# A change to a kernel

A Trainium2 kernel in Tile. Each change is traced through the code before it is run; then its result is given, and at the end why.

## The inputs

From the reference program:

~~~python
D_MODEL = 1024
BATCH = 1
SEQ = 1024
DEPTH = 1
CONV_DIM = D_MODEL
CONV_KERNEL = 31
SSM_EXPAND = 2
SSM_DIM = SSM_EXPAND * D_MODEL
SSM_HEAD_DIM = 64
SSM_HEADS = SSM_DIM // SSM_HEAD_DIM
SSM_GROUPS = 4
SSM_STATE = 128
SSM_CONV = 4
SSM_CHUNK = 128
SSM_BC = 2 * SSM_GROUPS * SSM_STATE
FFN_DIM = 2816
FFN_CONV = 3
DN_ALPHA = (2 * DEPTH) ** 0.25
DN_BETA = (8 * DEPTH) ** -0.25
LN_EPS = 1e-5
RMS_EPS = 1e-5
IN_SIZES = (2 * CONV_DIM, SSM_DIM, SSM_DIM + SSM_BC, SSM_HEADS, D_MODEL, D_MODEL)
IN_DIM = sum(IN_SIZES)
kernel_name = "hybrid_conformer_ssd_deepnorm"
_drawn_inputs = setup_inputs
def setup_inputs(seed: int = 0) -> dict:
    key = jax.random.key(seed)
    ks = jax.random.split(key, 32)
    f32 = jnp.float32
    nrm = lambda k, shape, s: (jax.random.normal(k, shape, f32) * s).astype(f32)
    gain = lambda k, shape: 1.0 + 0.05 * jax.random.normal(k, shape, f32)
    small = lambda k, shape: 0.02 * jax.random.normal(k, shape, f32)
    dt0 = jnp.exp(jax.random.uniform(ks[12], (DEPTH, SSM_HEADS), f32)
                  * (math.log(0.1) - math.log(0.001)) + math.log(0.001))
    return {
        "x": jax.random.normal(ks[0], (BATCH, SEQ, D_MODEL), f32),
        "ln_in_g": gain(ks[1], (D_MODEL,)),
        "ln_in_b": small(ks[2], (D_MODEL,)),
        "w_in": nrm(ks[3], (DEPTH, D_MODEL, IN_DIM), D_MODEL ** -0.5),
        "conv_dw_w": nrm(ks[4], (DEPTH, CONV_KERNEL, CONV_DIM), CONV_KERNEL ** -0.5),
        "conv_dw_b": small(ks[5], (DEPTH, CONV_DIM)),
        "conv_ln_g": gain(ks[6], (DEPTH, CONV_DIM)),
        "conv_ln_b": small(ks[7], (DEPTH, CONV_DIM)),
        "w_conv_out": nrm(ks[8], (DEPTH, CONV_DIM, D_MODEL), DN_BETA * CONV_DIM ** -0.5),
        "ssm_conv_w": nrm(ks[9], (DEPTH, SSM_CONV, SSM_DIM + SSM_BC), SSM_CONV ** -0.5),
        "ssm_conv_b": small(ks[10], (DEPTH, SSM_DIM + SSM_BC)),
        "ssm_dt_bias": dt0 + jnp.log(-jnp.expm1(-dt0)),
        "ssm_a_log": jnp.log(jax.random.uniform(ks[13], (DEPTH, SSM_HEADS), f32, 1.0, 16.0)),
        "ssm_d": gain(ks[14], (DEPTH, SSM_HEADS)),
        "ssm_norm_w": gain(ks[15], (DEPTH, SSM_DIM)),
        "w_ssm_out": nrm(ks[16], (DEPTH, SSM_DIM, D_MODEL), DN_BETA * SSM_DIM ** -0.5),
        "w_o": nrm(ks[17], (DEPTH, D_MODEL, D_MODEL), DN_BETA * D_MODEL ** -0.5),
        "ln1_g": gain(ks[18], (DEPTH, D_MODEL)),
        "ln1_b": small(ks[19], (DEPTH, D_MODEL)),
        "w_ffn_up": nrm(ks[20], (DEPTH, D_MODEL, 2 * FFN_DIM), DN_BETA * D_MODEL ** -0.5),
        "ffn_dw_w": nrm(ks[21], (DEPTH, FFN_CONV, 2 * FFN_DIM), FFN_CONV ** -0.5),
        "ffn_dw_b": small(ks[22], (DEPTH, 2 * FFN_DIM)),
        "w_ffn_down": nrm(ks[23], (DEPTH, FFN_DIM, D_MODEL), DN_BETA * FFN_DIM ** -0.5),
        "ln2_g": gain(ks[24], (DEPTH, D_MODEL)),
        "ln2_b": small(ks[25], (DEPTH, D_MODEL)),
    }
def setup_inputs(seed=0):
    import zlib
    import numpy as np
    out = dict(_drawn_inputs(seed))
    spreads = {}
    factors = {'ln_in_b': 2.68,
     'conv_dw_b': 8.0,
     'conv_ln_g': 8.0,
     'conv_ln_b': 43.425,
     'ssm_conv_b': 8.0,
     'ssm_d': 8.0,
     'ssm_norm_w': 6.706,
     'ln1_b': 2.833,
     'ffn_dw_b': 8.0,
     'ln2_b': 2.812}
    for name, (base, spread) in spreads.items():
        noise = np.random.default_rng([zlib.crc32(name.encode()), seed]).standard_normal(out[name].shape)
        drawn = base * np.exp(spread * noise) if base else spread * noise
        out[name] = __import__('jax').numpy.asarray(drawn.astype(out[name].dtype))
    for name, factor in factors.items():
        out[name] = (out[name] * factor).astype(out[name].dtype)
    return out
~~~

## The kernel

This version passes the check below. Parts that the changes do not touch are left out, as marked.

~~~python
from contextlib import ExitStack
import concourse.bass as bass
import concourse.tile as tile
from concourse import mybir
from concourse.masks import make_identity, make_lower_triangular, make_upper_triangular
from concourse._compat import with_exitstack
F32 = mybir.dt.float32
F32R = mybir.dt.float32r
AF = mybir.ActivationFunctionType
ALU = mybir.AluOpType
AX = mybir.AxisListType
PSUM = bass.MemoryType.PSUM
DRAM = bass.MemoryType.DRAM
P = 128
D = 1024
T = 1024
HALF = 512
KD = D // P
FF = 2816
NF = FF // P
KC = 31
LEAD = 8
HEADS = 32
GROUPS = 4
HP = 64
ALPHA = 2.0 ** 0.25
EPS = 1e-5
PC_DTB = 0
PC_CW = 1
PC_CB = PC_CW + 8 * KC
PC_LG = PC_CB + 8
PC_LB = PC_LG + 8
PC_SW = PC_LB + 8
PC_SB = PC_SW + 24 * 4
PC_FW = PC_SB + 24
PC_FB = PC_FW + 44 * 3
PC_N = PC_FB + 44
RW_ING, RW_INB, RW_1G, RW_1B, RW_2G, RW_2B = (i * D for i in range(6))
RW_AL = 6 * D
RW_N = RW_AL + HEADS
CT_A, CT_G, CT_X, CT_B, CT_C, CT_DT, CT_GA, CT_GB = 0, 8, 16, 32, 36, 40, 41, 49
CT_N = 57
# ... lines 43 to 57 left out
):
    nc = tc.nc
    V, A, G, TE, SY = nc.vector, nc.scalar, nc.gpsimd, nc.tensor, nc.sync
    def pool(name, bufs=1, **kw):
        return tc.tile_pool(name=name, bufs=bufs, reuse_waits="tile", **kw)
    const = ctx.enter_context(tc.tile_pool(name="const", bufs=1))
    big = ctx.enter_context(tc.tile_pool(name="big", bufs=2))
    wst = ctx.enter_context(tc.tile_pool(name="wst", bufs=3))
    wsp = ctx.enter_context(tc.tile_pool(name="wsp", bufs=3))
    dram = ctx.enter_context(tc.tile_pool(name="scr", bufs=1, space=DRAM))
    pacc = ctx.enter_context(tc.tile_pool(name="pacc", bufs=4, space=PSUM))
    psm = ctx.enter_context(tc.tile_pool(name="psm", bufs=4, space=PSUM))
    n_ps = [0]
    def bank(which):
        n_ps[0] += 1
        pl, tag = (pacc, "acc") if which else (psm, "sm")
        return pl.tile([P, 512], F32, tag=tag, name=f"{tag}{n_ps[0]}")
    ident = const.tile([P, P], F32, name="ident")
    make_identity(nc, ident)
    edge = ctx.enter_context(pool("edge", side="right"))
    edge.tile([P, 56], F32, name="edge")
    mean_stack = ExitStack()
    mean_w = mean_stack.enter_context(pool("mean", side="right")).tile([P, P], F32, name="mean_w")
# ... lines 81 to 83 left out
    upper = statep.tile([P, P], F32, name="upper")
    make_upper_triangular(nc, upper, 1.0, diag=True)
    later = statep.tile([P, P], F32, name="later")
    make_lower_triangular(nc, later, 1.0, diag=False)
    ones = statep.tile([P, P], F32, name="ones")
    V.memset(ones, 1.0)
    eps = const.tile([P, 1], F32, name="eps")
    V.memset(eps, EPS)
    pc = const.tile([P, PC_N + 88], F32, name="pc")
    a_log = statep.tile([P, HEADS], F32, name="a_log")
    nskip = statep.tile([P, 2, 16], F32, name="nskip")
    pick = statep.tile([P, 4, 4], F32, name="pick")
# ... lines 96 to 98 left out
    u_halo = statep.tile([P, 24, 3], F32, name="u_halo")
    G.memset(u_halo, 0.0)
    v_halo = statep.tile([P, 8, KC - 1], F32, name="v_halo")
    G.memset(v_halo, 0.0)
    fold = statep.tile([2 * HEADS, HEADS], F32, name="fold")
    V.tensor_add(fold, ident[: 2 * HEADS, :HEADS], ident[: 2 * HEADS, HEADS : 2 * HEADS])
    states = [statep.tile([P, HALF], F32, name=f"state{g}") for g in range(GROUPS)]
    dts = [statep.tile([P, 4, HEADS], F32, name=n) for n in ("dtv", "wds")]
    edc = statep.tile([P, 2, 4, HEADS], F32, name="edc")
    cums = statep.tile([P, 4, HEADS], F32, name="cums")
    h_scr = [dram.tile([HALF, D], F32, name=f"h_scr{i}") for i in range(2)]
    h1_scr = dram.tile([T, D], F32, name="h1_scr")
    first_scr = [dram.tile([2, P, HALF], F32, name=f"first_scr{j}") for j in range(LEAD)]
    NK = NF // 2
    b11_scr = [dram.tile([P, HALF], F32, name=f"b11_scr{k}") for k in range(NK)]
    b2_scr, t32_scr, t41_scr = (
        [dram.tile([P, T], F32, name=f"{n}_scr{k}") for k in range(NK)] for n in ("b2", "t32", "t41")
    )
    c_scr = [dram.tile([8, P, HALF], F32, name=f"c_scr{i}") for i in range(2)]
    g_scr = [dram.tile([8, P, HALF], F32, name=f"g_scr{i}") for i in range(2)]
    e_scr = [dram.tile([HEADS, HALF], F32, name=f"e_scr{i}") for i in range(2)]
    cum_scr = [dram.tile([GROUPS, 4, 8, P], F32, name=f"cum_scr{i}") for i in range(2)]
    r_scr = [dram.tile([GROUPS, HALF], F32, name=f"r_scr{i}") for i in range(2)]
    y_scr = [dram.tile([8, P, HALF], F32, name=f"y_scr{i}") for i in range(2)]
    def weights(src, name, pl=None, eng=None, bufs=None):
        with tc.high_priority(offset=4000):
            st = wst.tile([P, D], F32, tag="st", name=f"st_{name}")
            SY.dma_start(st, src)
            w = (pl or wsp).tile([P, 2, D], F32R, tag="w", bufs=bufs, name=f"w_{name}")
            A.copy(w[:, 0, :], st)
            (eng or V).tensor_tensor(
                out=w[:, 1, :], in0=st, in1=w[:, 0, :].bitcast(F32), op=ALU.subtract
            )
        return w
    def weights_side_by_side(src, name):
        with tc.high_priority(offset=4000):
            st = wst.tile([P, D], F32, tag="st", name=f"st_{name}")
            SY.dma_start(st, src)
            w = wsp.tile([P, 2, D], F32R, tag="w", name=f"w_{name}")
            sv = st.rearrange("p (k c) -> p k c", k=KD)[:, :, :HEADS]
            wv = w[:, 0, : KD * 2 * HEADS].rearrange("p (k c) -> p k c", k=KD)
            hi, lo = wv[:, :, :HEADS], wv[:, :, HEADS:]
            A.copy(hi, sv)
            V.tensor_tensor(out=lo, in0=sv, in1=hi.bitcast(F32), op=ALU.subtract)
        return wv
    def big_tile(name):
        return big.tile([P, 2, KD, HALF], F32R, tag="big", name=name)
    def mm3(ps, wa, xa, start, stop, more=False):
        TE.matmul(ps, wa(0), xa(0), start=start, stop=False, skip_group_check=more)
        TE.matmul(ps, wa(0), xa(1), start=False, stop=False, skip_group_check=more)
        TE.matmul(ps, wa(1), xa(0), start=False, stop=stop, skip_group_check=more)
    def project(ps, w, xs):
        for k in range(KD):
            mm3(
                ps,
                lambda i: w[:, i, k * P : (k + 1) * P],
                lambda i: xs[:, i, k, :],
                k == 0,
                k == KD - 1,
            )
    def split_to(dst, j, src):
        A.copy(dst[:, 0, j, :], src)
        V.tensor_tensor(
            out=dst[:, 1, j, :], in0=src, in1=dst[:, 0, j, :].bitcast(F32), op=ALU.subtract
        )
    def transpose_to(dst, src, t, k0, n):
        for q in range(0, n, 4):
            pt = bank(0)
            for i in range(4):
                TE.transpose(
                    pt[:, i * P : (i + 1) * P], src[:, (q + i) * P : (q + i + 1) * P], ident
                )
            pv = pt.rearrange("p (k t) -> p k t", k=4)
            hi = dst[:, 0, k0 + q : k0 + q + 4, t * P : (t + 1) * P]
            lo = dst[:, 1, k0 + q : k0 + q + 4, t * P : (t + 1) * P]
            A.copy(hi, pv)
            V.tensor_tensor(out=lo, in0=pv, in1=hi.bitcast(F32), op=ALU.subtract)
    def row(pl, start, n, name, tag=None):
        r = pl.tile([P, n], F32, tag=tag or name, name=name)
        SY.dma_start(r, prow[start : start + n].partition_broadcast(P))
        return r
    def ln_part(pl, t, st, q):
        V.bn_stats(out=st[:, q, :], in_=t[:, q * 512 : (q + 1) * 512])
    def ln_stats(pl, tiles, name, sts=None):
        n = len(tiles)
        mv = pl.tile([P, n, 2], F32, tag="ln_mv", bufs=2, name=f"mv_{name}")
        rs = pl.tile([P, n], F32, tag="ln_rs", bufs=2, name=f"rs_{name}")
        for i, t in enumerate(tiles):
            if sts:
                st = sts[i]
            else:
                st = pl.tile([P, 2, 6], F32, tag="ln_st", bufs=2, name=f"st_{name}{i}")
                for q in range(2):
                    ln_part(pl, t, st, q)
            V.bn_aggr(out=mv[:, i, :], in_=st)
        A.activation(out=rs, in_=mv[:, :, 1], func=AF.Sqrt, bias=eps)
        V.reciprocal(out=rs, in_=rs)
        return mv, rs
    def ln_stats_act(pl, t, name):
        work = pl.tile([P, D], F32, tag="ln_work", name=f"work_{name}")
        mv = pl.tile([P, 1, 2], F32, tag="ln_mv", bufs=2, name=f"mv_{name}")
        rs = pl.tile([P, 1], F32, tag="ln_rs", bufs=2, name=f"rs_{name}")
        mean, var = mv[:, 0, 0:1], mv[:, 0, 1:2]
        A.activation(out=work, in_=t, func=AF.Identity, accum_out=var)
        A.mul(mean, var, -1.0 / D)
        A.activation(out=work, in_=t, func=AF.Square, bias=mean, accum_out=var)
        A.activation(out=rs, in_=var, func=AF.Sqrt, bias=eps, scale=1.0 / D)
        V.reciprocal(out=rs, in_=rs)
        return mv, rs
    def ln_apply(t, mv, rs, i, g, b, op=ALU.subtract):
        V.scalar_tensor_tensor(
            out=t, in0=t, scalar=mv[:, i, 0:1], in1=g, op0=op, op1=ALU.mult
        )
        V.scalar_tensor_tensor(
            out=t, in0=t, scalar=rs[:, i : i + 1], in1=b, op0=ALU.mult, op1=ALU.add
        )
    def ln_in(hh):
        hT = big_tile(f"hT{hh}")
        with pool(f"lnin{hh}", side="right") as pl:
            first = hh == 0
            xts, gb = [], []
            with tc.high_priority(offset=6000):
                for t in range(4):
                    xt = pl.tile([P, D], F32, tag="x", bufs=4, name=f"x{hh}_{t}")
                    r0 = hh * HALF + t * P
                    SY.dma_start(xt, x[r0 : r0 + P, :])
                    xts.append(xt)
                    if first and t == 1:
                        gb = [row(pl, RW_ING, D, "in_g"), row(pl, RW_INB, D, "in_b")]
            if not first:
                gb = [row(pl, RW_ING, D, "in_g"), row(pl, RW_INB, D, "in_b")]
            if first:
                SY.dma_start(pc[:, :PC_N], pcol[:, :PC_N])
                SY.dma_start(a_log, prow[RW_AL : RW_AL + HEADS].partition_broadcast(P))
                SY.dma_start(nskip.rearrange("p i k -> p (i k)"), pcol[:, PC_N:])
            for t, xt in enumerate(xts):
                with tc.high_priority(offset=(6000 - 1000 * (t // 2)) if first else 0):
                    if first and t >= 2:
                        mv, rs = ln_stats_act(pl, xt, f"in{hh}_{t}")
                        ln_apply(xt, mv, rs, 0, *gb, op=ALU.add)
                    else:
                        mv, rs = ln_stats(pl, [xt], f"in{hh}_{t}")
                        ln_apply(xt, mv, rs, 0, *gb)
                    SY.dma_start(h_scr[hh][t * P : (t + 1) * P, :], xt)
                    transpose_to(hT, xt, t, 0, KD)
        return hT
    def time_steps(pl, hh, ps):
        n2 = 2 * HEADS
        dtc = pl.tile([n2, HALF], F32, tag="yo", bufs=2, name=f"dtc{hh}")
        A.activation(
            out=dtc, in_=ps[:n2, :], func=AF.Identity, bias=pc[:n2, PC_DTB : PC_DTB + 1]
        )
        pt = bank(0)
        for c in range(4):
            TE.matmul(
                pt[:, c * HEADS : (c + 1) * HEADS],
                dtc[:, c * P : (c + 1) * P],
                fold,
                start=True,
                stop=True,
            )
        n = 4 * HEADS
        dtv, wds = (d.rearrange("p c h -> p (c h)") for d in dts)
        work = pl.tile([P, 8 * P], F32, tag="m", bufs=2, name=f"sp{hh}")
        v, s, s2, q, a = (work[:, i * n : (i + 1) * n] for i in range(5))
        ea = work[:, 5 * n : 6 * n + HEADS]
        e = ea[:, :n]
        V.tensor_scalar_mul(ea[:, n:], a_log, -1.0)
        V.tensor_copy(v, pt[:, :n])
        A.activation(out=e, in_=v, func=AF.Abs)
        A.activation(out=ea, in_=ea, func=AF.Exp, scale=-1.0)
        V.tensor_scalar_add(s, e, 2.0)
        V.reciprocal(out=s, in_=s)
# ... lines 272 to 280 left out
        V.scalar_tensor_tensor(out=q, in0=q, scalar=1.0, in1=s, op0=ALU.add, op1=ALU.mult)
        V.tensor_scalar_max(v, v, 0.0)
        V.scalar_tensor_tensor(out=dtv, in0=q, scalar=2.0, in1=v, op0=ALU.mult, op1=ALU.add)
        V.scalar_tensor_tensor(
            out=a.rearrange("p (c h) -> p c h", c=4),
            in0=dts[0],
            scalar=-1.0,
            in1=ea[:, n:].unsqueeze(1).to_broadcast([P, 4, HEADS]),
            op0=ALU.mult,
            op1=ALU.mult,
        )
        pa = bank(0)
        for c in range(4):
            TE.matmul(
                pa[:HEADS, c * P : (c + 1) * P],
                a[:, c * HEADS : (c + 1) * HEADS],
                upper,
                start=True,
                stop=True,
            )
        eh = pl.tile([HEADS, HALF], F32, tag="yo", bufs=2, name=f"sp_eh{hh}")
        cum = pl.tile([HEADS, HALF], F32, tag="xsd", name=f"sp_cum{hh}")
        A.activation(out=eh, in_=pa[:HEADS], func=AF.Exp)
        V.tensor_copy(cum, pa[:HEADS])
        for g in range(GROUPS):
            G.dma_start(
# ... lines 307 to 309 left out
        G.dma_start(e_scr[hh], eh)
        pc_t = bank(0)
        for c in range(4):
            TE.matmul(
                pc_t[:, c * HEADS : (c + 1) * HEADS],
                cum[:, c * P : (c + 1) * P],
                ident[:HEADS, :HEADS],
                start=True,
                stop=True,
            )
        V.tensor_copy(cums.rearrange("p c h -> p (c h)"), pc_t[:, :n])
        pe = bank(0)
        for i, m in enumerate((later, ones)):
            TE.matmul(pe[:, i * n : (i + 1) * n], m, a, start=True, stop=True)
        ev = edc.rearrange("p i c h -> p (i c h)")
        A.activation(out=ev, in_=pe[:, : 2 * n], func=AF.Exp)
        V.tensor_mul(wds, dtv, edc[:, 0].rearrange("p c h -> p (c h)"))
    def column(hh, hT, ct):
        ps = bank(1)
        project(ps, weights(wcol[ct], f"c{hh}_{ct}"), hT)
        return ps
    def first_columns(hh, hT, cts):
        wd = weights_side_by_side(wcol[cts[0]], f"c{hh}_{cts[0]}")
        ws = [weights(wcol[ct], f"c{hh}_{ct}", eng=None if hh else G) for ct in cts[1:]]
        pss = [bank(1) for _ in cts]
        for q in range(2):
            ts = slice(q * 256, (q + 1) * 256)
            for j in range(2):
                for k in range(KD):
                    TE.matmul(
                        pss[0][: 2 * HEADS, ts],
                        wd[:, k, :],
                        hT[:, j, k, ts],
                        start=j == 0 and k == 0,
                        stop=j == 1 and k == KD - 1,
                    )
            for w, ps in zip(ws, pss[1:]):
                for n, (i, j) in enumerate(((0, 0), (1, 0), (0, 1))):
                    for k in range(KD):
                        TE.matmul(
                            ps[:, ts],
                            w[:, i, k * P : (k + 1) * P],
                            hT[:, j, k, ts],
                            start=n == 0 and k == 0,
                            stop=n == 2 and k == KD - 1,
                        )
        return pss
    def conv4(pl, hh, ps, j):
        u = pl.tile([P, HALF + 3], F32, tag="u", bufs=3, name=f"u{hh}_{j}")
        o = pl.tile([P, HALF], F32, tag="xbc", bufs=12, name=f"xbc{hh}_{j}")
        wc = PC_SW + j * 4
        A.copy(u[:, 3:], ps)
        A.copy(u[:, :3], u_halo[:, j, :])
        A.activation(out=o, in_=ps, func=AF.Identity, scale=pc[:, wc + 3 : wc + 4])
        for k in range(3):
            V.scalar_tensor_tensor(
                out=o,
                in0=u[:, k : k + HALF],
                scalar=pc[:, wc + k : wc + k + 1],
                in1=o,
                op0=ALU.mult,
                op1=ALU.add,
            )
        if hh == 0:
            A.copy(u_halo[:, j, :], u[:, HALF : HALF + 3])
        A.activation(out=o, in_=o, func=AF.Silu, bias=pc[:, PC_SB + j : PC_SB + j + 1])
        return o
    def glu(pl, hh, hT, i):
        pa, pg = bank(1), bank(1)
        wa = weights(wcol[CT_A + i], f"ga{hh}_{i}")
        project(pa, wa, hT)
        wg = weights(wcol[CT_G + i], f"gg{hh}_{i}")
        project(pg, wg, hT)
        v = pl.tile([P, HALF + KC - 1], F32, tag="v", bufs=4, name=f"v{hh}_{i}")
        s = pl.tile([P, HALF], F32, tag="sig", name=f"sig{hh}_{i}")
        A.activation(out=s, in_=pg, func=AF.Sigmoid)
        A.copy(v[:, : KC - 1], v_halo[:, i, :])
        V.tensor_mul(v[:, KC - 1 :], pa, s)
        if hh == 0:
            A.copy(v_halo[:, i, :], v[:, HALF:])
        return v
    def conv31(pl, hh, vs):
        accs = {}
        for i, v in vs:
            wc = PC_CW + i * KC
            c = pl.tile([P, HALF], F32, tag="c", bufs=2, name=f"c{hh}_{i}")
# ... lines 396 to 414 left out
        for i, _ in vs:
            SY.dma_start(c_scr[hh][i], accs[i])
    def z_gate(pl, hh, hT, g):
        zs = []
        for i in range(0, 4, 2):
            pss = [bank(1) for _ in range(2)]
            for k, ps in enumerate(pss):
                project(ps, weights(wz[4 * g + i + k], f"z{hh}_{g}_{i + k}"), hT)
            for k, ps in enumerate(pss):
                z = pl.tile([P, HALF], F32, tag="zs", bufs=5, name=f"zs{hh}_{g}_{i + k}")
                A.activation(out=z, in_=ps, func=AF.Silu)
                zs.append(z)
        return zs
    def ssd_group(pl, hh, g, xT, BT, CT, gate):
        S = states[g]
        h8 = slice(8 * g, 8 * g + 8)
        acc = pl.tile([P, 4, HALF], F32, tag="ys", name=f"ys{hh}_{g}")
        ev = e_scr[hh].rearrange("(g i j) t -> g j i t", j=2, i=4)
        for j in range(2):
            G.dma_start(acc[j * HP : (j + 1) * HP], ev[g, j].partition_broadcast(HP))
        def heads(t):
            return t.rearrange("p (h q) -> p h q", h=8)
        def per_head(t):
            return t.unsqueeze(2).to_broadcast([P, 8, HP])
        def by_tile(t):
            return t.rearrange("p (i t) -> p i t", i=4)
        for c in range(4):
# ... lines 442 to 449 left out
            if not last:
                TE.transpose(pb[:, :P], BT[:, cs], ident)
                bt = pl.tile([P, P], F32, tag="bt", name=f"bt{nm}")
                A.copy(bt, pb[:, :P])
            TE.matmul(pb[:, P : 2 * P], BT[:, cs], CT[:, cs], start=True, stop=True)
            m = pl.tile([P, 8, P], F32, tag="m", bufs=2, name=f"m{nm}")
# ... lines 456 to 466 left out
            cbm = pl.tile([P, P], F32, tag="cbm", name=f"cbm{nm}")
            V.tensor_mul(cbm, pb[:, P : 2 * P], upper)
            xs = pl.tile([P, HALF], F32, tag="xs", name=f"xs{nm}")
# ... lines 470 to 472 left out
            if not last:
                xsd = pl.tile([P, HALF], F32, tag="xsd", name=f"xsd{nm}")
# ... lines 475 to 477 left out
            V.tensor_tensor(out=m, in0=m, in1=cbm.unsqueeze(1).to_broadcast([P, 8, P]), op=ALU.mult)
            if not first:
                po = bank(0)
                for i in range(4):
                    ts = slice(i * P, (i + 1) * P)
                    TE.matmul(po[:, ts], S[:, ts], CT[:, cs], start=True, stop=True)
                V.tensor_tensor(out=acc[:, :, cs], in0=by_tile(po), in1=acc[:, :, cs], op=ALU.mult)
            if not last:
                pn = bank(0)
                TE.matmul(pn, bt, xsd, start=True, stop=True)
                if first:
                    V.tensor_copy(S, pn)
                else:
                    V.tensor_tensor(
                        out=heads(S), in0=heads(S), in1=per_head(edc[:, 1, c, h8]), op=ALU.mult
                    )
                    V.tensor_add(S, S, pn)
            py = bank(0)
            for h in range(8):
                TE.matmul(
# ... lines 498 to 502 left out
                )
            if first:
                A.copy(acc[:, :, cs], by_tile(py))
            else:
                V.tensor_tensor(out=acc[:, :, cs], in0=acc[:, :, cs], in1=by_tile(py), op=ALU.add)
        zs = gate()
        ss = pl.tile([P, HALF], F32, tag="ss", name=f"ss{hh}_{g}")
        for i, y in enumerate(xT):
# ... lines 511 to 518 left out
            else:
                sq = pl.tile([P, HALF], F32, tag="yo", bufs=2, name=f"sq{hh}_{g}_{i}")
                A.activation(out=sq, in_=y, func=AF.Square)
                V.tensor_add(ss, ss, sq)
        def normed(yT):
            pm = bank(0)
            for c in range(4):
                TE.matmul(
# ... lines 527 to 529 left out
            r = pl.tile([4, P], F32, tag="rr", name=f"rr{hh}_{g}")
# ... lines 531 to 534 left out
            G.dma_start(ss, rd.partition_broadcast(P))
            for i, y in enumerate(xT):
                k = 4 * g + i
                V.scalar_tensor_tensor(
                    out=y, in0=y, scalar=nskip[:, 0, k : k + 1], in1=ss,
                    op0=ALU.mult, op1=ALU.mult,
                )
                split_to(yT, (g % 2) * 4 + i, y)
        return normed
    def ssm_out_first(pl, hh, yT):
        for j in range(8):
            w = weights(wssm[j, 0], f"so{hh}_{j}")
            ps = bank(1)
            project(ps, w, yT)
            y = pl.tile([P, HALF], F32, tag="ya", bufs=2, name=f"ya{hh}_{j}")
            A.copy(y, ps)
            SY.dma_start(y_scr[hh][j], y)
    def mixers(hh, hT):
        pre = first_columns(hh, hT, (CT_DT, CT_B, CT_C))
        with pool(f"mixers{hh}") as pl:
            time_steps(pl, hh, pre[0])
            for g in range(GROUPS):
                BT = conv4(pl, hh, column(hh, hT, CT_B + g) if g else pre[1], 16 + g)
                CT = conv4(pl, hh, column(hh, hT, CT_C + g) if g else pre[2], 20 + g)
                xT = [
                    conv4(pl, hh, column(hh, hT, CT_X + 4 * g + i), 4 * g + i) for i in range(4)
                ]
                if g == 3:
                    ssm_out_first(pl, hh, yT)
                if g % 2:
                    yT = big_tile(f"yT{hh}_{g - 1}")
                if g:
                    done(yT)
                vs = [(i, glu(pl, hh, hT, i)) for i in (2 * g, 2 * g + 1)]
                done = ssd_group(pl, hh, g, xT, BT, CT, lambda: z_gate(pl, hh, hT, g))
                with tc.high_priority(offset=-1500):
                    conv31(pl, hh, vs)
            for j in range(8):
                pg = bank(1)
                project(pg, weights(wcol[CT_GA + j], f"gt{hh}_{j}"), hT)
                ga = pl.tile([P, HALF], F32, tag="ya", bufs=2, name=f"gt{hh}_{j}")
                A.activation(out=ga, in_=pg, func=AF.Sigmoid)
                SY.dma_start(g_scr[hh][j], ga)
                if j == 1:
                    done(yT)
        return yT
    def combine(hh, hT, yT):
        with pool(f"comb{hh}") as pl:
            mb, gates = [], {}
            def gate(j):
                pg = bank(1)
                project(pg, weights(wcol[CT_GB + j], f"gb{hh}_{j}"), hT)
                gb = pl.tile([P, HALF], F32, tag="gate", bufs=3, name=f"gb{hh}_{j}")
                A.activation(out=gb, in_=pg, func=AF.Sigmoid)
                gates[j] = gb
            gate(0)
            gate(1)
            for j in range(8):
                if 0 < j < 7:
                    gate(j + 1)
                gb = gates[j]
                ya = pl.tile([P, HALF], F32, tag="yb", bufs=2, name=f"yb{hh}_{j}")
                SY.dma_start(ya, y_scr[hh][j])
                ps = bank(1)
                project(ps, weights(wssm[j, 1], f"sp{hh}_{j}"), yT)
                m = pl.tile([P, HALF], F32, tag=f"mb{j}", name=f"mb{hh}_{j}")
                V.tensor_add(m, ya, ps)
                V.tensor_mul(m, m, gb)
                mb.append(m)
            with tc.high_priority(offset=300):
                cs = []
                for i in range(8):
                    c = pl.tile([P, HALF], F32, tag=f"c{i}", name=f"cc{hh}_{i}")
                    SY.dma_start(c, c_scr[hh][i])
                    cs.append(c)
                def temp(name, bufs=1):
                    return pl.tile([P, HALF], F32, tag=name, bufs=bufs, name=f"{name}_{hh}")
                mean = temp("mean")
                G.tensor_add(mean, cs[0], cs[1])
                for c in cs[2:]:
                    G.tensor_add(mean, mean, c)
                pm = bank(0)
                TE.matmul(pm, mean_w, mean, start=True, stop=True)
                var = temp("var")
                for i, c in enumerate(cs):
                    V.tensor_tensor(out=c, in0=c, in1=pm, op=ALU.subtract)
                    if i == 0:
                        A.activation(out=var, in_=c, func=AF.Square)
                    else:
                        sq = pl.tile([P, HALF], F32, tag="sq", bufs=2, name=f"csq{hh}_{i}")
                        A.activation(out=sq, in_=c, func=AF.Square)
                        G.tensor_add(var, var, sq)
                pv = bank(0)
                TE.matmul(pv, mean_w, var, start=True, stop=True)
                A.activation(out=var, in_=pv, func=AF.Sqrt, bias=eps)
                V.reciprocal(out=var, in_=var)
                sT = pl.tile([P, 2, KD, HALF], F32R, tag="sT", name=f"sT{hh}")
                for i, c in enumerate(cs):
                    V.tensor_mul(c, c, var)
                    A.activation(
# ... lines 635 to 642 left out
            for j in range(8):
                ga = pl.tile([P, HALF], F32, tag="gate", bufs=3, name=f"gl{hh}_{j}")
# ... lines 645 to 651 left out
    def out_proj(pl, rs, hh, mixT):
        g = row(pl, RW_1G, D, "ln1_g")
        b = row(pl, RW_1B, D, "ln1_b")
        for t in range(4):
            SY.dma_start(rs[t], h_scr[hh][t * P : (t + 1) * P, :])
        sts = [pl.tile([P, 2, 6], F32, name=f"st_o{hh}_{t}") for t in range(4)]
        for q in range(2):
            pss = [bank(1) for _ in range(4)]
            for kp in range(4):
                w = weights(wo[q, kp], f"wo{hh}_{q}_{kp}")
                for t in range(4):
                    for k in range(2):
                        mm3(
                            pss[t],
                            lambda i: mixT[:, i, 2 * kp + k, t * P : (t + 1) * P],
                            lambda i: w[:, i, k * HALF : (k + 1) * HALF],
                            kp == 0 and k == 0,
                            kp == 3 and k == 1,
                        )
            for t in range(4):
                r = rs[t][:, q * HALF : (q + 1) * HALF]
                V.scalar_tensor_tensor(
                    out=r, in0=r, scalar=ALPHA, in1=pss[t], op0=ALU.mult, op1=ALU.add
                )
                ln_part(pl, rs[t], sts[t], q)
        for t in range(4):
            mv, rstd = ln_stats(pl, rs[t : t + 1], f"o{hh}_{t}", sts[t : t + 1])
            ln_apply(rs[t], mv, rstd, 0, g, b)
    def out_proj_pairs(pl, rs, mixT, g, b, done):
        for t in range(4):
            SY.dma_start(rs[t], h_scr[1][t * P : (t + 1) * P, :])
        for pair in range(2):
# ... lines 684 to 703 left out
            for t in ts:
                mv, rstd = ln_stats(pl, rs[t : t + 1], f"o1_{t}")
                ln_apply(rs[t], mv, rstd, 0, g, b)
                done(t)
    def product(ps, w, xs, first):
        for k in range(4):
            mm3(
                ps,
                lambda i: w(i)[:, k * P : (k + 1) * P],
                lambda i: xs(i)[:, k, :],
                first and k == 0,
                k == 3,
                not first,
            )
    def split_pair(pl, src, name, n=D, bufs=None, tag="w"):
        w = pl.tile([P, 2, n], F32R, tag=tag, bufs=bufs, name=f"w_{name}")
        A.copy(w[:, 0, :], src)
        V.tensor_tensor(out=w[:, 1, :], in0=src, in1=w[:, 0, :].bitcast(F32), op=ALU.subtract)
        return w
    def ffn_blocks(tp, qp, mixT):
        g, b = row(tp, RW_1G, D, "ln1_g"), row(tp, RW_1B, D, "ln1_b")
        rows = [tp.tile([P, D], F32, tag="row", bufs=3, name=f"r{t}") for t in range(4)]
        for t in range(4):
            SY.dma_start(rows[t], h1_scr[t * P : (t + 1) * P, :])
        def by_channels(r):
            pv = []
            for q in range(2):
                pt = bank(0)
                for i in range(4):
                    c = (4 * q + i) * P
                    TE.transpose(pt[:, i * P : (i + 1) * P], r[:, c : c + P], ident)
                pv.append(pt.rearrange("p (k t) -> p k t", k=4))
            return pv
        def parts(dst, src):
            A.copy(dst(0), src)
            V.tensor_tensor(out=dst(1), in0=src, in1=dst(0).bitcast(F32), op=ALU.subtract)
        b1 = big_tile("h1b1")
        raw = tp.tile([P, KD, HALF], F32, name="h1raw")
# ... lines 742 to 747 left out
        sums = [qp.tile([P, 2, 4, HALF], F32R, name=f"h1s{i}") for i in (1, 2, 3)]
        rest = [tp.tile([P, D], F32, tag="row", bufs=3, name=f"r{4 + t}") for t in range(4)]
        b2, kept = [], []
        def block_sums(t):
# ... lines 752 to 755 left out
            t0, t1, t2 = (
                tp.tile([P, 4, P], F32, tag=f"ts{i}", bufs=n, name=f"ts{i}_{t}")
# ... lines 758 to 785 left out
    def up_first(upp, fp, bl, j):
# ... lines 787 to 789 left out
        else:
            with tc.high_priority(offset=4000):
                st = wst.tile([P, D], F32, tag="st", name=f"st_ue{j}")
                SY.dma_start(st, wup[2 * j])
                w = [upp.tile([P, D], F32R, tag="o", bufs=3, name=f"ue{i}_{j}") for i in range(2)]
# ... lines 795 to 797 left out
        for q, block in enumerate(("b11", "b21")):
            product(ps, lambda i: w[i][:, q * HALF : (q + 1) * HALF], bl[block], q == 0)
            f = fp.tile([P, HALF], F32, tag="first", bufs=2, name=f"first{q}_{j}")
            A.copy(f, ps)
            A.dma_start(first_scr[j][q], f)
    def up_weights(upp, j):
        with tc.high_priority(offset=2000):
            r1 = wst.tile([P, D], F32, tag="st", name=f"ra{j}")
            SY.dma_start(r1, wup[2 * j])
            if j:
                r2 = upp.tile([P, D], F32, tag="raw", bufs=3, name=f"rb{j}")
            else:
                r2 = wst.tile([P, D], F32, tag="st", name=f"rb{j}")
# ... lines 811 to 813 left out
            s3 = upp.tile([P, HALF], F32, tag="s3", name=f"s3_{j}")
# ... lines 815 to 822 left out
    def up_pair(upp, us, bl, j, kept, ws):
        ue, w24, w10, w3 = ws or up_weights(upp, j)
        ug, uv = us[2 * j % 3], us[(2 * j + 1) % 3]
        s = upp.tile([P, HALF], F32, tag="s", bufs=3, name=f"s{j}")
        early, late = slice(2, 2 + HALF), slice(2 + HALF, 2 + T)
        ps, pz = bank(1), bank(0)
        def t2():
            product(ps, lambda i: w24[:, i, :HALF], bl["t2"], False)
            with tc.high_priority(offset=300):
                A.copy(s, ps)
# ... lines 833 to 852 left out
        with tc.high_priority(offset=300):
# ... lines 854 to 859 left out
        V.tensor_tensor(out=uv[:, early], in0=pz, in1=s, op=ALU.subtract)
        os = []
        j = j // 2 + j % 2 * NK
        for jj, u in ((j, ug), (NF + j, uv)):
            o = upp.tile([P, T], F32, tag="o", bufs=3, name=f"fo{jj}")
# ... lines 865 to 879 left out
        A.activation(out=og, in_=og, func=AF.Silu, bias=pc[:, PC_FB + j : PC_FB + j + 1])
# ... lines 881 to 895 left out
        V.tensor_tensor(out=t[:, early], in0=a[:, late], in1=b[:, late], op=ALU.subtract)
        V.tensor_tensor(out=a[:, late], in0=a[:, early], in1=a[:, late], op=ALU.subtract)
        V.tensor_tensor(out=t[:, late], in0=t[:, early], in1=a[:, early], op=ALU.subtract)
        V.tensor_tensor(out=a[:, early], in0=b[:, early], in1=t[:, late], op=ALU.add)
        G.dma_start(t32_scr[j - NK], t)
        G.dma_start(t41_scr[j - NK], a)
    def down(upp, dp):
        LAST, EARLY = 8, 5
        X, Y = [bank(1) for _ in range(4)], [bank(0) for _ in range(4)]
        def flat_big(name):
            return big_tile(name).bitcast(F32).rearrange("p i k t -> p (i k t)")
        kept, rows = flat_big("c3"), flat_big("rows")
        c3 = [kept[:, k * HALF : (k + 1) * HALF] for k in range(NK)]
        c4 = [dp.tile([P, HALF], F32, name=f"c4_{k}") for k in range(NK - 1)]
        c4.append(upp.tile([P, HALF], F32, tag="s3", name="c4_last"))
        rs = [rows[:, t * D : (t + 1) * D] for t in range(8)]
        sts = [dp.tile([P, 2, 6], F32, name=f"st_f{t}") for t in range(8)]
        E, L = slice(0, HALF), slice(HALF, D)
        gb = []
        def load_rows(p, w):
# ... lines 916 to 922 left out
            if p == 2:
                for n, start in (("g", RW_2G), ("b", RW_2B)):
                    r = upp.tile([P, D], F32, tag="o", bufs=3, name=f"ln2_{n}")
                    G.dma_start(r, prow[start : start + D].partition_broadcast(P))
                    gb.append(r)
        def add(dst, x, y):
            V.tensor_tensor(out=dst, in0=x, in1=y, op=ALU.add)
        n_steps, n_raw = 0, 0
        def raw(name):
            nonlocal n_raw
            n_raw += 1
            pl, tag = ((wst, "st"), (upp, "raw"))[n_raw % 2]
            return pl.tile([P, D], F32, tag=tag, bufs=3, name=f"{name}_{n_raw}")
        last = []
        def load(p, k):
# ... lines 938 to 948 left out
            with tc.high_priority(offset=4000):
# ... lines 950 to 979 left out
                if p == 6 and k >= NK - 4:
                    if not last:
                        last.append(big_tile("last").rearrange("p i k t -> p (i k t)"))
                    w = last[0][:, (k - NK + 4) * 2 * D : (k - NK + 5) * 2 * D]
                    w = w.rearrange("p (i n) -> p i n", i=2)
                else:
                    own = n_steps % 2 and n_steps > 2
                    w = (dp if own else wsp).tile(
                        [P, 2, D], F32R, tag="w", bufs=3, name=f"w_dn{p}_{k}"
                    )
                cuts = ((slice(0, D), st),) if w_st is not c3[k] and w_st is not c4[k] else (
                    (E, w_st), (L, st[:, L])
                )
                for cs, src in cuts:
                    A.copy(w[:, 0, cs], src)
                    V.tensor_tensor(
                        out=w[:, 1, cs], in0=src, in1=w[:, 0, cs].bitcast(F32), op=ALU.subtract
                    )
            n_steps += 1
            return w
        def block(ps, w, t, first, k):
            mm3(
                ps,
                lambda i: w[:, i, HALF + t * P : HALF + (t + 1) * P],
                lambda i: w[:, i, :HALF],
                first and k == 0,
                k == NK - 1,
                not first,
            )
        def own(ps, r, cs, op):
            V.scalar_tensor_tensor(out=r[:, cs], in0=r[:, cs], scalar=ALPHA, in1=ps, op0=ALU.mult, op1=op)
        def more(ps, r, cs, op):
            V.tensor_tensor(out=r[:, cs], in0=r[:, cs], in1=ps, op=op)
        def one(t):
            own(X[t], rs[t], E, ALU.add)
        def two(t):
            more(Y[t], rs[t], E, ALU.add)
            ln_part(dp, rs[t], sts[t], 0)
        def six(t):
            own(X[t], rs[t], L, ALU.subtract)
        def seven(t):
            own(Y[t], rs[4 + t], L, ALU.add)
        def five(t):
            more(X[t], rs[4 + t], L, ALU.subtract)
            ln_part(dp, rs[4 + t], sts[4 + t], 1)
        def four(t):
            more(Y[t], rs[t], L, ALU.add)
            ln_part(dp, rs[t], sts[t], 1)
            ln_out(upp, t, rs[t], *gb, sts[t])
        def three(t):
            own(X[t], rs[4 + t], E, ALU.add)
            ln_part(dp, rs[4 + t], sts[4 + t], 0)
            ln_out(upp, 4 + t, rs[4 + t], *gb, sts[4 + t])
        products = (
            (X, True, one),
# ... lines 1035 to 1040 left out
        )
        for p, (banks, first, then) in enumerate(products):
            end = NK - LAST if p == 6 else NK
            for k in range(end):
                w = load(p, k)
                for t in range(4):
                    block(banks[t], w, t, first, k)
                if k == 4 and p in (0, 1, 2, 4):
                    load_rows(p, w)
            ws = {k: load(p, k) for k in range(end, NK)}
            for t in range(4):
                for k in ws:
                    block(banks[t], ws[k], t, first, k)
                then(t)
    def ln_out(dp, t, r, g, b, st):
        with tc.high_priority(offset=200 if t == 7 else 0):
            mv, rstd = ln_stats(dp, [r], f"f{t}", [st])
            halves = [slice(q * HALF, (q + 1) * HALF) for q in range(2)]
            for cs in halves:
                ln_apply(r[:, cs], mv, rstd, 0, g[:, cs], b[:, cs])
                SY.dma_start(out[t * P : (t + 1) * P, cs], r[:, cs])
    hT = ln_in(0)
    yT = mixers(0, hT)
    mixT = combine(0, hT, yT)
    hT = ln_in(1)
    with pool("rows0") as pl:
        rs = [pl.tile([P, D], F32, name=f"r0_{t}") for t in range(4)]
        out_proj(pl, rs, 0, mixT)
        for t in range(4):
            SY.dma_start(h1_scr[t * P : (t + 1) * P, :], rs[t])
    yT = mixers(1, hT)
    state_stack.close()
    mixT = combine(1, hT, yT)
    mean_stack.close()
    ffn_stack = ExitStack()
    qp = ffn_stack.enter_context(pool("ffq", side="right"))
    with pool("trans") as tp:
        bl = ffn_blocks(tp, qp, mixT)
    upp = ctx.enter_context(pool("up"))
    us = [upp.tile([P, T + 32], F32, name=f"u{i}") for i in range(3)]
    for u in us:
        G.memset(u[:, :2], 0.0)
    with pool("firsts", side="right") as fp:
        for j in range(LEAD):
            if j == LEAD - 1:
                ws = up_weights(upp, 0)
            up_first(upp, fp, bl, j)
    kept = []
    with tc.manual_schedule(engines={mybir.EngineType.PE}):
        pairs = [up_pair(upp, us, bl, 0, kept, ws)]
        next(pairs[0])
        next(pairs[0])
        for j in range(1, NF + 1):
            if j < NF:
                pairs.append(up_pair(upp, us, bl, j, kept, None))
                next(pairs[j])
            next(pairs[j - 1], None)
            if j < NF:
                next(pairs[j])
# ... lines 1100 to 1102 left out
_OUT = "out_0_dram"
def _pack(inputs):
    import numpy as np
    a = {k: np.asarray(v) for k, v in inputs.items()}
    def cols(w):
        n = w.shape[1] // P
        return w.reshape(w.shape[0] // P, P, n, P).transpose(2, 1, 0, 3)
    def flat(w):
        return np.ascontiguousarray(w).reshape(*w.shape[:-2], w.shape[-2] * w.shape[-1])
    w_in = a["w_in"][0]
    o = np.cumsum([0, D, D, 2 * D, 2 * D, 512, 512, HEADS, D, D])
    part = [w_in[:, o[i] : o[i + 1]] for i in range(9)]
    ca, cg, cz, cx, cb, cc, cdt, cga, cgb = part
    dt_pad = np.concatenate([cdt, np.zeros((D, P - HEADS), cdt.dtype)], axis=1)
    wcol = np.concatenate([flat(cols(w)) for w in (ca, cg, cx, cb, cc, dt_pad, cga, cgb)])
    def rows(w, n):
        kt = w.shape[0] // P
        return flat(w.reshape(kt // 2, 2, P, n, HALF).transpose(3, 0, 2, 1, 4))
    def chan(v):
        return v.reshape(*v.shape[:-1], v.shape[-1] // P, P)
    def taps(w):
        c = chan(w)
        return c.transpose(2, 1, 0).reshape(P, -1)
    dtb = np.concatenate([a["ssm_dt_bias"][0], np.zeros(P - HEADS, np.float32)])[:, None]
    pcol = np.concatenate(
        [
# ... lines 1129 to 1169 left out
def kernel(**inputs):
# ... lines 1171 to 1174 left out
    args = [
        nc.dram_tensor(k, v.shape, mybir.dt.from_np(v.dtype), kind="ExternalInput").ap()
        for k, v in arrays.items()
    ]
    args.append(nc.dram_tensor(_OUT, (T, D), F32, kind="ExternalOutput").ap())
# ... lines 1180 to 1184 left out
~~~

## The check

Each version is built for the chip and then run in the instruction-level simulator with its race detector on. The run must end, and the outputs must be finite and agree with the reference within bounds. A version can fail by a data race, a semaphore race, a deadlock, NaN or inf, wrong values, a read of memory that it has not written, or a refusal by the build. The simulator fills memory that was never written with NaN and refuses most reads of bytes that still belong to an earlier tile. Tile gives a tile its slot at its first write; tiles of one tag take their slots in the order in which the code first writes them, while other ready work may be reordered; a deadlock over slots is found when the kernel is built.

## Change 1, to the kernel above

~~~diff
--- before.py
+++ after.py
@@ -130,16 +130,24 @@
                 out=w[:, 1, :], in0=st, in1=w[:, 0, :].bitcast(F32), op=ALU.subtract
             )
         return w
-    def weights_side_by_side(src, name):
-        with tc.high_priority(offset=4000):
-            st = wst.tile([P, D], F32, tag="st", name=f"st_{name}")
-            SY.dma_start(st, src)
-            w = wsp.tile([P, 2, D], F32R, tag="w", name=f"w_{name}")
-            sv = st.rearrange("p (k c) -> p k c", k=KD)[:, :, :HEADS]
-            wv = w[:, 0, : KD * 2 * HEADS].rearrange("p (k c) -> p k c", k=KD)
-            hi, lo = wv[:, :, :HEADS], wv[:, :, HEADS:]
-            A.copy(hi, sv)
-            V.tensor_tensor(out=lo, in0=sv, in1=hi.bitcast(F32), op=ALU.subtract)
+    def raw_weights(ct, name):
+        st = wst.tile([P, D], F32, tag="st", name=f"st_{name}")
+        SY.dma_start(st, wcol[ct])
+        return st
+    def split_weights(st, name):
+        w = wsp.tile([P, 2, D], F32R, tag="w", name=f"w_{name}")
+        A.copy(w[:, 0, :], st)
+        V.tensor_tensor(
+            out=w[:, 1, :], in0=st, in1=w[:, 0, :].bitcast(F32), op=ALU.subtract
+        )
+        return w
+    def weights_side_by_side(st, name):
+        w = wsp.tile([P, 2, D], F32R, tag="w", name=f"w_{name}")
+        sv = st.rearrange("p (k c) -> p k c", k=KD)[:, :, :HEADS]
+        wv = w[:, 0, : KD * 2 * HEADS].rearrange("p (k c) -> p k c", k=KD)
+        hi, lo = wv[:, :, :HEADS], wv[:, :, HEADS:]
+        A.copy(hi, sv)
+        V.tensor_tensor(out=lo, in0=sv, in1=hi.bitcast(F32), op=ALU.subtract)
         return wv
     def big_tile(name):
         return big.tile([P, 2, KD, HALF], F32R, tag="big", name=name)
@@ -196,8 +204,8 @@
         return mv, rs
     def ln_stats_act(pl, t, name):
         work = pl.tile([P, D], F32, tag="ln_work", name=f"work_{name}")
-        mv = pl.tile([P, 1, 2], F32, tag="ln_mv", bufs=2, name=f"mv_{name}")
-        rs = pl.tile([P, 1], F32, tag="ln_rs", bufs=2, name=f"rs_{name}")
+        mv = pl.tile([P, 1, 2], F32, tag="ln_mva", bufs=2, name=f"mv_{name}")
+        rs = pl.tile([P, 1], F32, tag="ln_rsa", bufs=2, name=f"rs_{name}")
         mean, var = mv[:, 0, 0:1], mv[:, 0, 1:2]
         A.activation(out=work, in_=t, func=AF.Identity, accum_out=var)
         A.mul(mean, var, -1.0 / D)
@@ -214,25 +222,28 @@
         )
     def ln_in(hh):
         hT = big_tile(f"hT{hh}")
+        cts, ws = (CT_DT, CT_B, CT_C), []
         with pool(f"lnin{hh}", side="right") as pl:
             first = hh == 0
-            xts, gb = [], []
+            xts, gb, raw = [], [], []
             with tc.high_priority(offset=6000):
                 for t in range(4):
                     xt = pl.tile([P, D], F32, tag="x", bufs=4, name=f"x{hh}_{t}")
                     r0 = hh * HALF + t * P
                     SY.dma_start(xt, x[r0 : r0 + P, :])
                     xts.append(xt)
-                    if first and t == 1:
+                    if first and t == 0:
                         gb = [row(pl, RW_ING, D, "in_g"), row(pl, RW_INB, D, "in_b")]
-            if not first:
-                gb = [row(pl, RW_ING, D, "in_g"), row(pl, RW_INB, D, "in_b")]
+                    elif first:
+                        raw.append(raw_weights(cts[t - 1], f"c0_{cts[t - 1]}"))
             if first:
                 SY.dma_start(pc[:, :PC_N], pcol[:, :PC_N])
                 SY.dma_start(a_log, prow[RW_AL : RW_AL + HEADS].partition_broadcast(P))
                 SY.dma_start(nskip.rearrange("p i k -> p (i k)"), pcol[:, PC_N:])
+            else:
+                gb = [row(pl, RW_ING, D, "in_g"), row(pl, RW_INB, D, "in_b")]
             for t, xt in enumerate(xts):
-                with tc.high_priority(offset=(6000 - 1000 * (t // 2)) if first else 0):
+                with tc.high_priority(offset=6000 if first else 0):
                     if first and t >= 2:
                         mv, rs = ln_stats_act(pl, xt, f"in{hh}_{t}")
                         ln_apply(xt, mv, rs, 0, *gb, op=ALU.add)
@@ -241,7 +252,15 @@
                         ln_apply(xt, mv, rs, 0, *gb)
                     SY.dma_start(h_scr[hh][t * P : (t + 1) * P, :], xt)
                     transpose_to(hT, xt, t, 0, KD)
-        return hT
+                    if first and t == 1:
+                        ws.append(weights_side_by_side(raw[0], f"c0_{cts[0]}"))
+                    if first and 1 <= t <= 2:
+                        ws.append(split_weights(raw[t], f"c0_{cts[t]}"))
+        if not first:
+            with tc.high_priority(offset=4000):
+                ws = [weights_side_by_side(raw_weights(cts[0], f"c1_{cts[0]}"), f"c1_{cts[0]}")]
+            ws += [weights(wcol[ct], f"c1_{ct}") for ct in cts[1:]]
+        return hT, ws
     def time_steps(pl, hh, ps):
         n2 = 2 * HEADS
         dtc = pl.tile([n2, HALF], F32, tag="yo", bufs=2, name=f"dtc{hh}")
@@ -328,12 +347,11 @@
         ps = bank(1)
         project(ps, weights(wcol[ct], f"c{hh}_{ct}"), hT)
         return ps
-    def first_columns(hh, hT, cts):
-        wd = weights_side_by_side(wcol[cts[0]], f"c{hh}_{cts[0]}")
-        ws = [weights(wcol[ct], f"c{hh}_{ct}", eng=None if hh else G) for ct in cts[1:]]
-        pss = [bank(1) for _ in cts]
-        for q in range(2):
-            ts = slice(q * 256, (q + 1) * 256)
+    def first_columns(hh, hT, wd, *ws):
+        pss = [bank(1) for _ in range(3)]
+        n = HALF if hh else HALF // 2
+        for q in range(HALF // n):
+            ts = slice(q * n, (q + 1) * n)
             for j in range(2):
                 for k in range(KD):
                     TE.matmul(
@@ -344,14 +362,14 @@
                         stop=j == 1 and k == KD - 1,
                     )
             for w, ps in zip(ws, pss[1:]):
-                for n, (i, j) in enumerate(((0, 0), (1, 0), (0, 1))):
+                for m, (i, j) in enumerate(((0, 0), (1, 0), (0, 1))):
                     for k in range(KD):
                         TE.matmul(
                             ps[:, ts],
                             w[:, i, k * P : (k + 1) * P],
                             hT[:, j, k, ts],
-                            start=n == 0 and k == 0,
-                            stop=n == 2 and k == KD - 1,
+                            start=m == 0 and k == 0,
+                            stop=m == 2 and k == KD - 1,
                         )
         return pss
     def conv4(pl, hh, ps, j):
@@ -549,8 +567,8 @@
             y = pl.tile([P, HALF], F32, tag="ya", bufs=2, name=f"ya{hh}_{j}")
             A.copy(y, ps)
             SY.dma_start(y_scr[hh][j], y)
-    def mixers(hh, hT):
-        pre = first_columns(hh, hT, (CT_DT, CT_B, CT_C))
+    def mixers(hh, hT, ws):
+        pre = first_columns(hh, hT, *ws)
         with pool(f"mixers{hh}") as pl:
             time_steps(pl, hh, pre[0])
             for g in range(GROUPS):
@@ -1059,16 +1077,16 @@
             for cs in halves:
                 ln_apply(r[:, cs], mv, rstd, 0, g[:, cs], b[:, cs])
                 SY.dma_start(out[t * P : (t + 1) * P, cs], r[:, cs])
-    hT = ln_in(0)
-    yT = mixers(0, hT)
+    hT, ws = ln_in(0)
+    yT = mixers(0, hT, ws)
     mixT = combine(0, hT, yT)
-    hT = ln_in(1)
+    hT, ws = ln_in(1)
     with pool("rows0") as pl:
         rs = [pl.tile([P, D], F32, name=f"r0_{t}") for t in range(4)]
         out_proj(pl, rs, 0, mixT)
         for t in range(4):
             SY.dma_start(h1_scr[t * P : (t + 1) * P, :], rs[t])
-    yT = mixers(1, hT)
+    yT = mixers(1, hT, ws)
     state_stack.close()
     mixT = combine(1, hT, yT)
     mean_stack.close()
~~~

### Trace

1. The diff, hunk by hunk.
   - `raw_weights`, `split_weights` and `weights_side_by_side(st, name)` split loading from splitting. They use `wst` tag "st" and `wsp` tag "w".
   - `ln_stats_act` gets its own tags "ln_mva" and "ln_rsa".
   - `ln_in`: the rows load after x tile 0, raw weights load after x tiles 1 to 3, all four tiles have offset 6000, splits follow t == 1 and t == 2, and for `hh == 1` three weight tiles are made at the end. It returns `hT, ws`.
   - `first_columns(hh, hT, wd, *ws)` makes no weights and uses chunk n = 512 for hh 1 and 256 for hh 0. The inner index is renamed `m`.
   - `mixers(hh, hT, ws)` passes them on. The main sequence calls `ln_in(1)`, then `out_proj`, then `mixers(1, hT, ws)`.

2. Helpers. In the old version, load and split sat under one `high_priority` block. The new `split_weights` writes `w[:, 0, :]` with `A.copy` from `st`, then `w[:, 1, :]` with a Vector subtract that reads both. Tile orders these by tracked accesses. Both halves, 2 x 1024 elements, are written before any matmul. In `weights_side_by_side`, hi fills columns 0:32 and lo fills 32:64 of each of 8 blocks, so 512 columns, and `wv` covers exactly those. The reader `wd[:, k, :]` is 64 columns. This closes.

3. Tags "ln_mva" and "ln_rsa". Does any reader look for the old tag? `mean, var` are views of `mv`, and the tile is returned to `ln_apply`. Each has two slots, and t = 2 and t = 3 use one each. `var` is written by `accum_out` before `A.mul(mean, var, -1.0 / D)` reads it. The growth is four small slots in the `lnin` pool. This closes.

4. `ln_in(0)`, slots of "st" (`wst`, bufs=3).
   - t = 0: rows load. t = 1: `raw.append(raw_weights(cts[0], ...))`, slot 0. t = 2: cts[1], slot 1. t = 3: cts[2], slot 2.
   - Three tiles fill three slots and no earlier "st" tile exists, so no wait arises.
   - The apply loop at t = 1 uses raw[0] and, since `1 <= t <= 2`, raw[1]. At t = 2 it uses raw[2]. So `ws` = DT, B, C, matching `wd, *ws`.
   - "w" slots: three tiles in three slots. The next "w" tile in code order is made in `mixers(0)` by `column` for X, after the readers in `first_columns(0)`. Are those readers able to run? Their banks are `bank(1)` tiles 1 to 3 of tag "acc" and nothing earlier holds that tag. They need `hT` only, which is written by `transpose_to` with "sm" banks. This closes.

5. `gb` for `first`: made at t == 0 inside the load loop, before any `ln_apply`. For hh 1 it is made in the new `else` before the apply loop. Both paths define it. This closes.

6. `first_columns` chunks. hh 0: n = 256, q = 0, 1, slices 0:256 and 256:512. hh 1: n = 512, q = 0 only, slice 0:512. 512 fp32 columns are 2048 bytes, one bank, which the Trainium skill's PSUM page gives as the limit of a matmul's output. The rename to `m` prevents `n` from being overwritten while `ts` is in use. Group flags: start at m = 0, k = 0 and stop at m = 2, k = 7. For hh 0 the second chunk's start clears the bank's bits only after the first chunk's group has stopped, and it overwrites its own columns. This closes.

7. `ln_in(1)`, "st" slots. `raw_weights(cts[0], ...)` is split at once, and two `weights(...)` calls follow. Each "st" tile is released after its own copy and subtract. This closes for tag "st".

8. `ln_in(1)`, "w" slots. The question: who frees them, and what lies between? The pool is `wsp = ...tile_pool(name="wsp", bufs=3)`. The three new tiles are w_c1_40 (CT_DT), w_c1_32 (CT_B) and w_c1_36 (CT_C). Their "w" predecessors are the weights of `combine(0)`, read by matmuls earlier in code. Once those end, the three new tiles occupy all three slots. They depend only on DRAM weights, so they can always be written. Their only readers are the matmuls of `first_columns(1, ...)`, inside `mixers(1, hT, ws)`.

9. Next in code is `out_proj(pl, rs, 0, mixT)`. Its first trip, q = 0, runs `pss = [bank(1) for _ in range(4)]`, and at kp = 0 `w = weights(wo[q, kp], ...)`, with `pl=None`, so `wsp`, tag "w", default bufs 3. That is a fourth "w" tile after the three held. Its first write, `A.copy(w[:, 0, :], st)`, needs one of the three slots, so it waits for all matmuls that read one of the w_c1 tiles.

10. Could those matmuls simply be reordered ahead of `out_proj`? `hT` of half 1 is ready and Tile may reorder ready work. But they write `pss = [bank(1) for _ in range(3)]`, tag "acc" of `pacc`, bufs=4. Tiles of one tag are first written in code order. Before these three come out_proj's banks: four at q = 0 and four at q = 1. The first of them, `pss[0]` at q = 0, is first written by `mm3` with `w[:, i, k * HALF : (k + 1) * HALF]`, which needs wo0_0. So the DT matmul cannot make its first write until all eight earlier "acc" tiles have been written, and the first of those cannot be written without wo0_0.

11. The cycle is closed: w_wo0_0_0 waits for a "w" slot; the slot waits for the `first_columns(1)` matmuls; these wait for the "acc" order behind out_proj's banks; those wait for w_wo0_0_0. Even without the order rule, only four "acc" slots exist, but the rule alone suffices. Is there any other release? `tc.high_priority(offset=4000)` changes priority, not the first-write order in "w": the w_c1 tiles stand before the wo tiles in code. The `rows0` pool does not own "w". No alternative holds.

12. The same check on the old version: the three w_c1 tiles were made inside `first_columns(1)`, after `out_proj`, so the 8 wo tiles (2 q x 4 kp) had passed through the ring and been released by their own matmuls. The move across `out_proj` is what closes the cycle.

13. Hidden lines: parts of `combine` and `time_steps` are left out, but the cycle lies in `ln_in`, `out_proj` and `first_columns`, all fully printed in the relevant lines.

14. Weighing. The data paths, indices and PSUM shapes close. One fault remains and it does not depend on a schedule: a three-slot ring filled by tiles whose readers sit behind eight banks that need a fourth ring tile. The forecast is a deadlock over slots, found while the kernel is built.

Verdict before the run: it deadlocks (chance of passing: 4 in 100).

### Result

The version deadlocked.

~~~text
DeadlockException: Deadlock detected!
Tile w_wo0_0_0_5253 (needed by I-5254, InstTensorCopy from kernel.py::128) is waiting for a slot of tag 'w' of pool 'wsp' (bufs=3); all of that tag's slots are held by w_c1_32_5220, w_c1_36_5225, w_c1_40_5215.
Tile st_wo0_0_3_5338 (needed by I-5339, InstDMACopy from kernel.py::126) is waiting for a slot of tag 'st' of pool 'wst' (bufs=3); all of that tag's slots are held by st_wo0_0_0_5251, st_wo0_0_1_5280, st_wo0_0_2_5309.
If the tiles on a line above must be live at the same time, raise bufs= for their tag or give some of them another tag.
  line 1198, in kernel: with tile.TileContext(nc, schedule_with_timeline_sim=True) as tc:
~~~

## Trying a fix

Steps 8 to 11 found this: w_c1_40, w_c1_32 and w_c1_36 hold all three "w" slots, so w_wo0_0_0 waits; st_wo0_0_3 is its consequence. The repair must create the half-1 tiles after `out_proj`; `mixers` does so without extra memory.

~~~diff
--- before.py
+++ after.py
@@ -257,8 +257,4 @@
                     if first and 1 <= t <= 2:
                         ws.append(split_weights(raw[t], f"c0_{cts[t]}"))
-        if not first:
-            with tc.high_priority(offset=4000):
-                ws = [weights_side_by_side(raw_weights(cts[0], f"c1_{cts[0]}"), f"c1_{cts[0]}")]
-            ws += [weights(wcol[ct], f"c1_{ct}") for ct in cts[1:]]
         return hT, ws
     def time_steps(pl, hh, ps):
@@ -569,4 +565,8 @@
             SY.dma_start(y_scr[hh][j], y)
     def mixers(hh, hT, ws):
+        if hh:
+            with tc.high_priority(offset=4000):
+                wd = weights_side_by_side(raw_weights(CT_DT, f"c1_{CT_DT}"), f"c1_{CT_DT}")
+            ws = [wd] + [weights(wcol[ct], f"c1_{ct}") for ct in (CT_B, CT_C)]
         pre = first_columns(hh, hT, *ws)
         with pool(f"mixers{hh}") as pl:
~~~

The eight wo tiles now precede the w_c1 tiles in the "w" and "st" rings, and each is released by `out_proj` matmuls that wait on nothing from `mixers(1)`. The three w_c1 tiles then fill three slots just before their readers. No tile or byte is added. The half-0 preload and the 512-column chunk stay; a second fault in the reordered `ln_in(0)` is the remaining risk, and it looks small. Chance of passing: 91 in 100.

The patched version passed the check.

The run confirms that the cycle is gone and that the half-0 preload and the 512-column chunk pass together; no run tested either alone, and the patched version was not run on a chip. The patch cures the fault but gives up half 1's early weights. "The repair must create the half-1 tiles after `out_proj`" is too strong: a fourth "w" slot would also break the cycle, if SBUF has room; no run tried it. The matmuls of `out_proj` release only the wo tiles of the "w" ring: an "st" tile is released by its own copy and subtract.

## Why change 1 failed

The case turns on the check's rule that tiles of one tag are first written in code order. It applies twice: to the ring of weights and to the "acc" banks, so ready operands do not let the matmuls of `first_columns(1)` pass those of `out_proj`.

On a chip. The build stops while the instructions are being ordered, so no program exists and nothing reaches a chip.

The trace in hindsight. The forecast was right, and by the real cause. Steps 8 to 11 decided it, and they hold in what the verdict needs. The aside in step 11, that only four "acc" slots exist even without the order rule, lends no support: without that rule the three banks of `first_columns(1)` would fit in those four slots and could run first, so the cycle needs the rule. The counts hold on recounting: 3 slots, 3 tiles, 4 x 2 banks, 2 x 4 `wo` tiles.

Step 8's remark on the predecessors from `combine(0)` touches partly left-out lines, but the verdict does not rest on it. Step 7 closes the "st" ring for the three new tiles alone; the message's "st" line concerns the `wo` loads stuck behind the "w" ring. The message gives the holders and the waiting tiles but not the half of the cycle that runs through the banks, which step 10 drew from the order rule.

The patched version's pass supports the closings of steps 3 to 6, whose lines it keeps. No second fault showed.

To carry over. When the first write of a tile is moved ahead of another phase that draws on the same tag, count the slots left to that phase. If they are too few, check whether the readers that would free one write tiles, of any tag, queued behind that phase's own.
